# A change to a kernel

A Trainium2 kernel in raw Bass. Each change is traced through the code before it is run; then its result is given, and at the end why.

## The inputs

From the reference program:

~~~python
D_MODEL = 1024
BATCH = 1
SEQ = 512
DEPTH = 2
DEC_BATCH = 8
DEC_SEQ = 1
PAST_LEN = 2048
PAGE_SIZE = 128
N_EVEN = (DEPTH + 1) // 2
N_ODD = DEPTH // 2
D_FF = ((8 * D_MODEL // 3 + 127) // 128) * 128
RMS_EPS = 1e-6
ROPE_THETA = 10000.0
CHUNK = 128
Q_BLOCK = 128
RET_HEADS = 4
RET_DK = D_MODEL // 8
RET_DV = D_MODEL // 4
SSM_HEADS = 16
SSM_HEAD_DIM = 64
SSM_D_INNER = SSM_HEADS * SSM_HEAD_DIM
SSM_STATE = 64
SSM_GROUPS = 2
CONV_W = 4
CONV_DIM = SSM_D_INNER + 2 * SSM_GROUPS * SSM_STATE
HYB_IN = 2 * RET_HEADS * RET_DK + 2 * RET_HEADS * RET_DV + SSM_D_INNER + CONV_DIM + SSM_HEADS
HYB_MIX = RET_HEADS * RET_DV + SSM_D_INNER
MLA_HEADS = 16
Q_LORA = 512
KV_LORA = 256
QK_NOPE = 64
QK_ROPE = 32
V_DIM = 64
MLA_IN = Q_LORA + KV_LORA + QK_ROPE
MLA_SCALE = (QK_NOPE + QK_ROPE) ** -0.5
kernel_name = 'hybrid_retention_ssd_mla_macaron_step'
~~~

The reference program's inputs, by name, type and shape:

~~~text
x_prompt: float32 [1, 512, 1024]
x_sample: float32 [8, 1, 1024]
state_ret: float32 [1, 8, 4, 128, 256]
state_ssm: float32 [1, 8, 16, 64, 64]
state_conv: float32 [1, 8, 3, 1280]
cache_ckv: float32 [1, 160, 128, 256]
cache_krope: float32 [1, 160, 128, 32]
page_table: int32 [8, 16]
norm_ffn1: float32 [2, 1024]
ffn1_w_in: float32 [2, 1024, 5632]
ffn1_w_out: float32 [2, 2816, 1024]
norm_mix: float32 [2, 1024]
norm_ffn2: float32 [2, 1024]
ffn2_w_in: float32 [2, 1024, 5632]
ffn2_w_out: float32 [2, 2816, 1024]
hyb_w_in: float32 [1, 1024, 5392]
hyb_w_out: float32 [1, 2048, 1024]
hyb_conv_w: float32 [1, 4, 1280]
hyb_conv_b: float32 [1, 1280]
hyb_dt_bias: float32 [1, 16]
hyb_a_log: float32 [1, 16]
hyb_d_skip: float32 [1, 16]
hyb_norm_w: float32 [1, 1024]
mla_w_in: float32 [1, 1024, 800]
mla_q_norm_w: float32 [1, 512]
mla_kv_norm_w: float32 [1, 256]
mla_w_uq: float32 [1, 512, 1536]
mla_w_uk: float32 [1, 256, 16, 64]
mla_w_uv: float32 [1, 256, 16, 64]
mla_w_o: float32 [1, 1024, 1024]
final_norm_w: float32 [1024]
~~~

## The kernel

This version passes the check below. Parts that the changes do not touch are left out, as marked.

~~~python
import numpy as np
import concourse.bass as bass
from concourse import mybir
from contextlib import ExitStack
F32 = mybir.dt.float32
F32R = mybir.dt.float32r
I32 = mybir.dt.int32
ALU = mybir.AluOpType
ACT = mybir.ActivationFunctionType
AX = mybir.AxisListType
RMAX = bass.bass_isa.ReduceOp.max
P = 128
D = 1024
KD = D // P
# ... lines 15 to 17 left out
TH = T // 2
# ... lines 19 to 30 left out
MH, NOPE, ROPE, VD = 16, 64, 32, 64
# ... lines 32 to 34 left out
R = 4
# ... lines 36 to 38 left out
V_COLS = 176
# ... lines 40 to 49 left out
    def step(self, name, chunks=0, unused=0):
        s = self.n % 2
        self.set_of[name], self.turn_of[name] = s, self.turns[s]
        self.turns[s] += 1
        self.n += 1
        self.first[name], self.count[name] = len(self.chunks), chunks + unused
        for c in range(chunks):
            self.chunks.append((name, c == chunks - 1, True))
        for c in range(unused):
            self.chunks.append((name, False, False))
        self.order.append(name)
# ... lines 61 to 67 left out
def make_plan(phases):
    plan = Plan()
# ... lines 70 to 77 left out
    while len(plan.chunks) % R or len(plan.chunks) < 0:
        plan.chunks.append(("pad", False, False))
    for _ in range(R):
# ... lines 81 to 86 left out
def hyb_steps(plan):
# ... lines 88 to 95 left out
    plan.step("ret sT")
    for p in range(NS // 2):
        plan.step(("ret outer", p))
        plan.step(("hin", 8 + p), 4)
        plan.step(("ret y", p))
    plan.step(("ret norm", 0))
    plan.step(("ret norm", 1))
    for g in HIN_REST:
        plan.step(("hin", g), 4)
    plan.step(("hin", 21), 2)
    plan.step("ssm dtT")
    plan.step("ssm xT0")
    plan.step("ssm xT1")
    plan.step("ssm BT")
    plan.step("ssm sums")
    for c in range(NTT):
        plan.step(("ssm sc", c))
        if c:
            plan.step(("ssm y", c - 1))
        plan.step(("ssm D", c))
    plan.step(("ssm y", NTT - 1))
    plan.step("ssm sT")
    plan.step("ssm dec")
    plan.step(("ssm outer", 0))
# ... lines 120 to 127 stand in the diff
    plan.step(("min", 1), 4)
    plan.step(("min", 2), 4)
    plan.step(("min", 3), 2)
    plan.step("mla cnorm")
    for g in range(8):
        plan.step(("uq", g), 2)
    plan.step("smp qlat")
    for g in range(4):
        plan.step(("uk", g), 1)
    plan.step(("smp S", 0))
    for g in range(2):
        plan.step(("uv", g), 2)
    plan.step(("smp S", 1))
    plan.step(("att S", 0))
    for h in range(MH + 1):
        if h + 1 < MH:
            plan.step(("att S", h + 1))
        plan.step(("att TO", h))
    plan.step("smp T")
    plan.step("att OT0")
    plan.step("smp O")
    plan.step("att OT1")
    for g in range(4):
        plan.step(("wo", g), 4)
def program(nc, io, phases=PHASES):
    plan = make_plan(phases)
    NCH = len(plan.chunks)
# ... lines 155 to 162 left out
    XT, _ = sb("residual", [P, KD, T])
    XH, XH_OFF = sb("x_high", [P, KD, T], F32R)
    XL, XL_OFF = sb("x_low", [P, KD, T], F32R)
    WRAW, _ = sb("w_raw", [P, R, CW])
    WH, WH_OFF = sb("w_high", [P, R, CW], F32R)
    WL, _ = sb("w_low", [P, R, CW], F32R)
    RSTD, _ = sb("rstd", [P, T])
    SQS, SQS_OFF = sb("square_sums", [P, 2, T])
    SQT, SQT_OFF = sb("squares", [P, 2, T])
    RCP = at("rcp", [P, T], SQT_OFF)
    VT, VT_OFF = sb("variance", [P, T])
    GU, GU_OFF = sb("gate_up", [P, 2, 2, T])
    SGT, SG_OFF = sb("silu_gate", [P, 2, T])
    HT, HT_OFF = sb("hidden", [P, 2, T])
    PV, _ = sb("vectors", [P, V_COLS])
    CON, _ = sb("constants", [P, 5, P])
    REGION = cursor[0]
    IDENT, ONES, UPTO, AFTER, NEGM = (CON[:, i, :] for i in range(5))
    HH = at("hidden_high", [P, KF, T], REGION, F32R)
    HL = at("hidden_low", [P, KF, T], REGION + KF * T * 4, F32R)
    PS = nc.alloc_psum_tensor("psum", [P, 8, 512], F32)
    stack = ExitStack()
    sem = lambda name: stack.enter_context(nc.semaphore(name))
    w_loaded = [sem(f"w_loaded{i}") for i in range(R)]
    w_high = sem("w_high_done")
    w_split = sem("w_split_done")
# ... lines 189 to 195 stand in the diff
    rcp_done, rstd_done = sem("rcp_done"), sem("rstd_done")
    silu_done, hid_done = sem("silu_done"), sem("hidden_done")
    hh_done, hl_done = sem("hidden_high_done"), sem("hidden_low_done")
    dve_seq, act_seq, pool_seq = sem("dve_seq"), sem("act_seq"), sem("pool_seq")
    out_stored = sem("outputs_stored")
    y_done = sem("y_done")
    def bank0(step):
        return 4 * plan.set_of[step]
    def acc(step, banks=4):
        return PS[:, bank0(step):bank0(step) + banks, 0:TH]
    def halves(ap):
        return ap.rearrange("p (b t) -> p b t", b=2)
    def wait_full(eng, step, i=None):
        n = plan.turn_of[step] + 1
        eng.wait_ge(acc_full[plan.set_of[step]], n if i is None else n + i)
    def wait_free(eng, step, i=None):
        n = plan.turn_of[step] + 1
        eng.wait_ge(acc_free[plan.set_of[step]], n if i is None else n + i)
    def acquire(pe, step, i=None):
        n = plan.turn_of[step]
        if n:
            pe.wait_ge(acc_free[plan.set_of[step]], n if i is None else n + i)
    nn_of = {}
    for n, ph in enumerate(phases):
# ... lines 220 to 227 left out
    def slot_free(eng, n, i=None, used=0, split=0):
        if n < R:
            return
        step, last, real = plan.chunks[n - R]
        if not real:
            eng.wait_ge(w_split, n - R + 1 if i is None else split * i + (n - R + 1))
        elif last:
            wait_full(eng, step, i)
        else:
            k = plan.used_through(n - R)
            eng.wait_ge(w_used, k if i is None else used * i + k)
    def split_high(act, n, i=None, used=0, split=0, per_slot=0):
        slot = n % R
        k = 16 * (n // R + 1)
        act.wait_ge(w_loaded[slot], k if i is None else 16 * per_slot * i + k)
        slot_free(act, n, i, used, split)
        nc.scalar.activation(WH[:, slot, :], WRAW[:, slot, :], ACT.Copy).then_inc(w_high, 1)
    def split_low(dve, n, i=None, per=0):
        slot = n % R
        dve.wait_ge(w_high, n + 1 if i is None else per * i + (n + 1))
        nc.vector.tensor_tensor(WL[:, slot, :], WRAW[:, slot, :], WH[:, slot, :].bitcast(F32),
                                ALU.subtract).then_inc(w_split, 1)
    def gemm(pe, step, mtiles, ktiles, rhs, i=None, split=0, before_k=None, cols=TH):
        acquire(pe, step, i)
        first, b0 = plan.first[step], bank0(step)
        blocks = [(k, m) for k in range(ktiles) for m in range(mtiles)]
        for c in range((len(blocks) + 3) // 4):
            n = first + c
            slot = n % R
            pe.wait_ge(w_split, n + 1 if i is None else split * i + (n + 1))
            for j, (k, m) in enumerate(blocks[4 * c:4 * c + 4]):
                if before_k and m == 0:
                    before_k(k)
                wh, wl = (w[:, slot, j * P:(j + 1) * P] for w in (WH, WL))
                xh, xl = rhs(k)
                for w, x, start, stop in ((wh, xh, k == 0, False), (wh, xl, False, False),
                                          (wl, xh, False, k == ktiles - 1)):
                    for half in range(2):
                        mm = nc.tensor.matmul(PS[:, b0 + 2 * m + half, 0:cols], w,
                                              x[:, half * cols:(half + 1) * cols], start=start, stop=stop)
            if 4 * c + 4 >= len(blocks):
                mm.then_inc(acc_full[plan.set_of[step]], 1)
            else:
                mm.then_inc(w_used, 1)
    def x_rhs(k):
        return XH[:, k, :], XL[:, k, :]
    def pe_stats(pe, step, nn):
        pe.wait_ge(squares_added, 4 * (nn + 1))
        b0 = bank0(step)
        for q in range(4):
            for j in range(2):
                mm = nc.tensor.matmul(PS[:, b0 + q, TH:TH + TQ], ONES, SQS[:, j, q * TQ:(q + 1) * TQ],
                                      start=j == 0, stop=j == 1)
        mm.then_inc(stats_full, 1)
    def first_wait(pe, nn):
        return lambda k: pe.wait_ge(xl_done, KD * nn + k + 1)
    e = Shared()
    e.AFTER, e.GU, e.GU_OFF, e.IDENT, e.NEGM, e.ONES = AFTER, GU, GU_OFF, IDENT, NEGM, ONES
    e.PS, e.PV, e.REGION, e.RSTD, e.SQS_OFF = PS, PV, REGION, RSTD, SQS_OFF
    e.SQT_OFF, e.UPTO, e.VT_OFF, e.WH, e.WH_OFF, e.WL = SQT_OFF, UPTO, VT_OFF, WH, WH_OFF, WL
    e.XH, e.XH_OFF, e.XL, e.acc, e.acc_free = XH, XH_OFF, XL, acc, acc_free
    e.acc_full, e.acquire, e.at, e.bank0, e.first_wait = acc_full, acquire, at, bank0, first_wait
    e.gemm, e.halves, e.io, e.nc, e.nn_of = gemm, halves, io, nc, nn_of
    e.out_stored, e.pe_stats, e.phases, e.plan, e.sem = out_stored, pe_stats, phases, plan, sem
    e.w_split, e.w_used, e.wait_free, e.wait_full, e.x_rhs = w_split, w_used, wait_free, wait_full, x_rhs
    hy = hyb_parts(e) if "hyb" in phases else None
    ml = mla_parts(e) if "mla" in phases else None
    block = stack.enter_context(nc.Block())
    @block.sync
    def _(sp):
        def chunk(n):
            if n >= R:
# ... lines 300 to 306 stand in the diff
            if n1 // R - n0 // R > 1:
                with sp.Fori(n0 // R, n1 // R) as i:
                    for s in range(R):
                        sp.wait_ge(w_split, R * i + (s + 1 - R))
                        sp.dma_start(WRAW[:, s, :], io["weights"][bass.ds(R * i + s, 1)]
                                     .rearrange("a p n -> (a p) n")).then_inc(w_loaded[s], 16)
# ... lines 313 to 318 stand in the diff
            weight_chunks(0, None)
        for s in range(R):
            sp.wait_ge(w_loaded[s], 16 * (NCH // R))
    @block.tensor
    def _(pe):
        def ffn(f):
            nn = nn_of[f]
            gemm(pe, (f, "in", 0), 2, KD, x_rhs, before_k=first_wait(pe, nn))
            pe_stats(pe, (f, "in", 0), nn)
            gemm(pe, (f, "in", 1), 2, KD, x_rhs)
            with pe.Fori(0, (KF - 2) // 2) as i:
                for g in (2, 3):
                    gemm(pe, (f, "in", g), 2, KD, x_rhs, i, 8)
            done = KF * (ffn_index[f] + 1)
            h_rhs = lambda k: (HH[:, k, :], HL[:, k, :])
            for g in (0, 1):
                gemm(pe, (f, "out", g), 2, KF, h_rhs,
# ... lines 336 to 342 stand in the diff
            elif ph == "hyb":
                hy.pe(pe)
            else:
                ml.pe(pe)
        acquire(pe, "final stats")
        pe_stats(pe, "final stats", NN)
    @block.scalar
    def _(act):
        ahead = [0]
        def splits(k):
# ... lines 353 to 362 stand in the diff
                act.wait_ge(squares_added, q)
            if nn and pair == 0:
                act.wait_ge(rstd_done, nn)
            nc.scalar.activation(SQT[:], XT[:, 2 * pair:2 * pair + 2, :], ACT.Square).then_inc(squares_done, 1)
        def highs(nn, pair):
            for m in range(2):
                t = 2 * pair + m
                nc.scalar.activation(XH[:, t, :], XT[:, t, :], ACT.Copy,
                                     scale=PV[:, norm_col[nn] + t:norm_col[nn] + t + 1]).then_inc(xh_done, 1)
        def stats(nn):
            act.wait_ge(rcp_done, nn + 1)
            nc.scalar.activation(RSTD[:], RCP[:], ACT.Sqrt).then_inc(rstd_done, 1)
        def silu(f, g, i=None):
            wait_free(act, (f, "in", g), i)
            nc.scalar.activation(SGT[:, g % 2, :], GU[:, g % 2, 0, :], ACT.Silu).then_inc(silu_done, 1)
        def hidden_high(f, g, i=None):
            n = KF * ffn_index[f] + g + 1
            act.wait_ge(hid_done, n if i is None else 2 * i + n)
            out = HH[:, g, :] if i is None else HH[:, bass.ds(2 * i + g, 1), :]
            src = HT[:, g % 2, :] if i is None else HT[:, g % 2:g % 2 + 1, :]
            nc.scalar.activation(out, src, ACT.Copy).then_inc(hh_done, 1)
        def ffn(f):
            nn = nn_of[f]
            for g in (0, 1):
# ... lines 387 to 390 left out
                if g:
                    splits(1)
                else:
                    wait_stored(act, f)
                hidden_high(f, g)
                if g:
                    splits(1)
            base = ahead[0]
            with act.Fori(0, (KF - 2) // 2) as i:
                for g in (2, 3):
                    n = base + 4 * (g - 2)
                    go = lambda m: split_high(act, m, i, 6, 8, 2)
                    go(n)
                    go(n + 1)
                    silu(f, g, i)
                    go(n + 2)
                    hidden_high(f, g, i)
                    go(n + 3)
            ahead[0] += 4 * (KF - 2)
            for g in range(4):
                splits(10)
                wait_free(act, (f, "out", g))
                squares(nn + 1, g)
# ... lines 414 to 424 stand in the diff
            if ph in FFNS:
                ffn(ph)
            elif ph == "hyb":
                hy.act(act, env)
            else:
                ml.act(act, env)
        stats(NN)
    @block.vector
    def _(dve):
        ahead = [0]
        seq = [0]
        def splits(k):
            for _ in range(k):
                split_low(dve, ahead[0])
                ahead[0] += 1
        def link(ins):
            seq[0] += 1
            ins.then_inc(dve_seq, 1)
            dve.wait_ge(dve_seq, seq[0])
        def lows(nn, pair):
            for m in range(2):
                t = 2 * pair + m
                dve.wait_ge(xh_done, KD * nn + t + 1)
                nc.vector.scalar_tensor_tensor(XL[:, t, :], XT[:, t, :],
                                               PV[:, norm_col[nn] + t:norm_col[nn] + t + 1],
                                               XH[:, t, :].bitcast(F32), ALU.mult,
                                               ALU.subtract).then_inc(xl_done, 1)
        def stats(step, nn):
            dve.wait_ge(stats_full, nn + 1)
            b0 = bank0(step)
            link(nc.vector.tensor_scalar(VT[:].rearrange("p (q t) -> p q t", q=4), PS[:, b0:b0 + 4, TH:TH + TQ],
# ... lines 456 to 458 left out
        def rstd4():
            return halves(RSTD[:]).unsqueeze(1).broadcast_to([P, 2, 2, TH])
# ... lines 461 to 468 left out
        def product(f, g, i=None):
            n = KF * ffn_index[f] + g + 1
            dve.wait_ge(silu_done, n if i is None else 2 * i + n)
            nc.vector.tensor_tensor(HT[:, g % 2, :], SGT[:, g % 2, :], GU[:, g % 2, 1, :],
                                    ALU.mult).then_inc(hid_done, 1)
        def hidden_low(f, g, i=None):
            n = KF * ffn_index[f] + g + 1
            dve.wait_ge(hh_done, n if i is None else 2 * i + n)
            if i is None:
# ... lines 478 to 482 left out
        def residual(step, pair, scale):
            wait_full(dve, step)
            x = XT[:, 2 * pair:2 * pair + 2, :].rearrange("p m (b t) -> p (m b) t", b=2)
            nc.vector.scalar_tensor_tensor(x, acc(step), scale, x, ALU.mult,
                                           ALU.add).then_inc(acc_free[plan.set_of[step]], 1)
        def ffn(f):
# ... lines 489 to 493 left out
                gate_up(f, g)
                if g:
                    splits(1)
                product(f, g)
                if g:
                    splits(1)
                else:
                    wait_stored(dve, f)
                hidden_low(f, g)
            base = ahead[0]
            with dve.Fori(0, (KF - 2) // 2) as i:
                for g in (2, 3):
                    n = base + 4 * (g - 2)
                    split_low(dve, n, i, 8)
                    split_low(dve, n + 1, i, 8)
                    gate_up(f, g, i)
                    split_low(dve, n + 2, i, 8)
                    product(f, g, i)
                    split_low(dve, n + 3, i, 8)
                    hidden_low(f, g, i)
            ahead[0] += 4 * (KF - 2)
            for g in range(4):
                splits(10)
                residual((f, "out", g), g, 0.5)
# ... lines 518 to 528 stand in the diff
            if ph in FFNS:
                ffn(ph)
            elif ph == "hyb":
                hy.dve(dve, env)
            else:
                ml.dve(dve, env)
        stats("final stats", NN)
        for t in range(KD):
            nc.vector.scalar_tensor_tensor(XT[:, t, :], XT[:, t, :], PV[:, V_FINAL + t:V_FINAL + t + 1],
# ... lines 538 to 546 stand in the diff
                if pair == 0:
                    pool.wait_ge(squares_done, q + 1)
                    nc.gpsimd.tensor_copy(SQS[:], SQT[:]).then_inc(squares_added, 1)
                else:
                    pool.wait_ge(squares_done, q + 1)
                    pool.wait_ge(squares_added, q)
                    nc.gpsimd.tensor_tensor(SQS[:], SQS[:], SQT[:], ALU.add).then_inc(squares_added, 1)
        norm_sums(0)
        stores = [0]
        env = Shared()
        env.norm_sums, env.stores = norm_sums, stores
        for ph in phases:
            if ph in FFNS:
                norm_sums(nn_of[ph] + 1)
            elif ph == "hyb":
                hy.pool(pool, env)
            else:
                ml.pool(pool, env)
        for t in range(KD):
            pool.wait_ge(y_done, t + 1)
            pool.dma_start(io["y"][:, t, :], XT[:, t, :]).then_inc(out_stored, 16)
            stores[0] += 1
        pool.wait_ge(out_stored, 16 * stores[0])
    stack.close()
# ... lines 571 to 583 left out
def lay_out(q, phases=PHASES):
# ... lines 585 to 607 left out
    w.append(np.zeros(((-n) % R + R, P, CW), f))
# ... lines 609 to 616 left out
    vectors = np.concatenate([columns(v) for v in vec] + [rows(a["hyb_dt_bias"][0]), rows(a["hyb_a_log"][0]),
                                                          kend.astype(f)], 1)
    i = np.arange(P)
    constants = np.stack([np.eye(P), np.ones((P, P)), i[:, None] <= i[None], i[:, None] > i[None],
                          np.where(i[None] <= i[:, None], 0.0, NEG)], 1).astype(f)
    tile = lambda m: np.ascontiguousarray(m.reshape(-1, P, m.shape[-1]).transpose(1, 0, 2))
    out = {"weights": np.concatenate(w, 0), "x": tile(x.T), "vectors": vectors, "constants": constants}
# ... lines 624 to 635 left out
def hyb_parts(e):
    nc, io, plan, at, sem, PS = e.nc, e.io, e.plan, e.at, e.sem, e.PS
    REGION, GU_OFF = e.REGION, e.GU_OFF
    IDENT, ONES, UPTO, AFTER, PV, RSTD = e.IDENT, e.ONES, e.UPTO, e.AFTER, e.PV, e.RSTD
    acc, bank0, halves = e.acc, e.bank0, e.halves
    wait_full, wait_free, acquire = e.wait_full, e.wait_free, e.acquire
    full = lambda step: e.acc_full[plan.set_of[step]]
    free = lambda step: e.acc_free[plan.set_of[step]]
    nn = e.nn_of["hyb"]
    before = e.phases[nn - 1] if nn else None
# ... lines 646 to 662 left out
    SQB = at("ret_squares", [P, 8, T], GU_OFF)
# ... lines 664 to 707 left out
    yg_done, ysq_done, yv_done, yr_done = sem("y_gated_done"), sem("y_squares_done"), sem("y_rcp_done"), sem("y_rstd_done")
# ... lines 709 to 711 left out
    def pe(pe):
        last = None
        def transposes(step, items, waits):
            acquire(pe, step)
# ... lines 716 to 720 left out
            mm.then_inc(full(step), 1)
# ... lines 722 to 736 left out
        for h in range(RH):
            step = ("ret S", h)
            acquire(pe, step)
# ... lines 740 to 743 left out
            mm.then_inc(full(step), 1)
            step2 = ("ret O", h)
            acquire(pe, step2)
# ... lines 747 to 760 left out
            mm.then_inc(full(step2), 1)
# ... lines 762 to 764 left out
        for p in range(NS // 2):
            step = ("ret outer", p)
            acquire(pe, step)
# ... lines 768 to 775 left out
            mm.then_inc(full(step), 1)
            hin(8 + p)
            step2 = ("ret y", p)
            acquire(pe, step2)
# ... lines 780 to 787 left out
            mm.then_inc(full(step2), 1)
        for n in range(2):
            step = ("ret norm", n)
            acquire(pe, step)
            pe.wait_ge(sq_done, n + 1)
            b = bank0(step)
            for hh in range(2):
                for half in range(2):
                    for m in range(2):
                        mm = nc.tensor.matmul(PS[:, b + 2 * hh + half, 0:TH], ONES,
                                              SQB[:, 4 * n + 2 * hh + m, half * TH:(half + 1) * TH],
                                              start=m == 0, stop=m == 1)
            mm.then_inc(full(step), 1)
# ... lines 801 to 814 left out
        step = "ssm sums"
        acquire(pe, step)
# ... lines 817 to 820 left out
        nc.tensor.matmul(PS[:, b, 64:128], ONES, la, start=True, stop=True).then_inc(full(step), 1)
        def ssm_scores(c):
            tok = slice(c * P, (c + 1) * P)
            step = ("ssm sc", c)
            acquire(pe, step)
            b = bank0(step)
            for g in range(2):
                rows = slice(64 * g, 64 * g + 64)
# ... lines 829 to 833 left out
            mm.then_inc(full(step), 1)
        def ssm_decays(c):
            step = ("ssm D", c)
            acquire(pe, step)
# ... lines 838 to 842 left out
            mm.then_inc(full(step), 1)
        def ssm_values(c):
            step = ("ssm y", c)
            acquire(pe, step)
# ... lines 847 to 853 left out
            for h in range(SH):
# ... lines 855 to 857 left out
                if c:
                    rows = slice(64 * g, 64 * g + 64)
                    mm = nc.tensor.matmul(out, SST[rows, (h % 8) * SHD:(h % 8 + 1) * SHD], CS[rows, h % 8, :],
                                          start=False, stop=True)
            mm.then_inc(full(step), 1)
# ... lines 863 to 871 left out
        step = "ssm dec"
        acquire(pe, step)
        wait_free(pe, "ssm sT")
        b = bank0(step)
        for g in range(2):
            mm = nc.tensor.matmul(PS[64 * g:64 * g + 64, b, 0:64].rearrange("p (b h) -> p b h", b=8),
                                  ONES[0:NS, 0:64], DECX[:, :, 8 * g:8 * g + 8], start=True, stop=True)
        mm.then_inc(full(step), 1)
        for k in range(2):
            step = ("ssm outer", k)
            acquire(pe, step)
            b = bank0(step)
            for j in range(4):
                for g in range(2):
                    mm = nc.tensor.matmul(PS[64 * g:64 * g + 64, b + j, :], BM[:, 4 * k + j, 64 * g:64 * g + 64],
                                          XDS[:, g * 512:(g + 1) * 512], start=True, stop=True)
            mm.then_inc(full(step), 1)
        step = "ssm ys"
        acquire(pe, step)
        wait_free(pe, ("ssm outer", 1))
        b = bank0(step)
        for k in range(NS):
            mm = nc.tensor.matmul(PS[0:2 * NS, b, :], CM[:, k, :], SSS[:, k, :], start=k == 0, stop=k == NS - 1)
        mm.then_inc(full(step), 1)
# ... lines 896 to 916 stand in the diff
            e.gemm(pe, ("hout", g), 2, 16, mixed, before_k=ready if g == 0 else None)
    def act(act, a):
        def silu_pair(step, x):
            wait_free(act, step)
            nc.scalar.activation(x, x, ACT.Silu).then_inc(gs_done, 1)
        a.splits(4)
        a.stats(nn)
        for g in range(1, 8):
            a.splits(4)
        for v in range(2):
            step = f"ret vT{v}"
            wait_full(act, step)
            b = bank0(step)
            for t in range(4):
                ins = nc.scalar.activation(VTOK[:, :, (4 * v + t) * P:(4 * v + t + 1) * P],
                                           PS[:, b + t, :].rearrange("p (j e) -> p j e", j=NTT), ACT.Copy)
            ins.then_inc(free(step), 1)
        for h in range(RH):
            step = ("ret O", h)
            wait_full(act, step)
            b = bank0(step)
            nc.scalar.activation(OB[:, 2 * h:2 * h + 2, 0:NP_], PS[:, b:b + 2, :], ACT.Copy)
            nc.scalar.activation(RST[:, h, :], PS[:, b + 2, 0:RDV], ACT.Copy).then_inc(free(step), 1)
# ... lines 940 to 943 left out
        for n in range(2):
            wait_free(act, ("ret y", 3))
            nc.scalar.activation(SQB[:, 4 * n:4 * n + 4, :], OB[:, 4 * n:4 * n + 4, :], ACT.Square).then_inc(sq_done, 1)
# ... lines 947 to 952 left out
        for g in HIN_REST:
# ... lines 954 to 959 left out
            else:
# ... lines 961 to 963 left out
                for m in range(2):
                    c = 2 * (g - 16) + m
                    w0 = PV[:, V_CONVW + c:V_CONVW + c + 1]
                    bias = PV[:, V_CONVB + c:V_CONVB + c + 1]
# ... lines 968 to 978 left out
        a.splits(2)
        nc.scalar.activation(DA[:, 0, :], PV[:, V_ALOG:V_ALOG + SH], ACT.Exp)
        act.wait_ge(dt_abs, 1)
        nc.scalar.activation(DE[:], DE[:], ACT.Exp, scale=-1.0).then_inc(dt_exp, 1)
        step = "ssm sums"
        wait_full(act, step)
        nc.scalar.activation(DX[:, 0, :], LA[:, 4, :], ACT.Exp)
        nc.scalar.activation(DEX[:].rearrange("p a b -> p (a b)"), PS[:, bank0(step), 0:128],
                             ACT.Exp).then_inc(free(step), 1)
        for c in range(NTT):
            step = ("ssm sc", c)
            wait_full(act, step)
            if c:
                wait_free(act, ("ssm sc", c - 1))
            b = bank0(step)
            nc.scalar.activation(CBE[:], PS[:, b + 2:b + 4, :].rearrange("p a b -> p (a b)"),
                                 ACT.Exp).then_inc(cbe_done, 1)
            step = ("ssm D", c)
            wait_full(act, step)
            if c:
                wait_full(act, ("ssm y", c - 1))
            b = bank0(step)
            nc.scalar.activation(EM[:].rearrange("p h i -> p (h i)"), PS[:, b:b + 4, :].rearrange("p a b -> p (a b)"),
# ... lines 1002 to 1007 stand in the diff
            act.wait_ge(yn_done, t // 4 + 1)
# ... lines 1009 to 1015 stand in the diff
        wait_full(act, ("hout", 3))
        for g in range(4):
            a.highs(nn + 1, g)
    def dve(dve, a):
        link = a.link
        def rstd_pair(step, out, signal=True):
            wait_full(dve, step)
            for m in range(2):
                ins = nc.vector.tensor_tensor(halves(out[:, m, :]), acc(step)[:, 2 * m:2 * m + 2, :], halves(RSTD[:]), ALU.mult)
            ins.then_inc(free(step), 1)
        def rotate(g):
            step = ("hin", g)
            wait_full(dve, step)
            for m in range(2):
                t = 2 * g + m
                dst = (QT if t < 4 else KT)[:, t % 4, :]
                scale = 1.0 if t < 4 else RDK ** -0.5
                src = acc(step)[:, 2 * m:2 * m + 2, :]
                stt = lambda out, i0, i1: nc.vector.scalar_tensor_tensor(halves(out), i0, scale, halves(i1),
                                                                         ALU.mult, ALU.mult)
                if t >= 2:
                    dve.wait_ge(rot_done, t - 1)
                stt(dst, src, CT[:])
# ... lines 1039 to 1059 left out
        step = "ret kT"
        wait_full(dve, step)
        b = bank0(step)
        nc.vector.tensor_tensor(KTOK[:], PS[:, b:b + 4, :].rearrange("p a (j d) -> p (a j) d", d=P),
                                PV[:, V_KEND:V_KEND + 16].unsqueeze(2).broadcast_to([P, 16, P]),
# ... lines 1065 to 1074 left out
        step = "ret sT"
# ... lines 1076 to 1099 left out
        for n in range(2):
            step = ("ret norm", n)
# ... lines 1102 to 1122 left out
        for g in HIN_REST:
# ... lines 1124 to 1145 left out
            for m in range(2):
                c = 2 * (g - 16) + m
                cr = CR[:, 2 * (g % 2) + m, :]
                w = [PV[:, V_CONVW + XBC * k + c:V_CONVW + XBC * k + c + 1] for k in range(CONV_W)]
# ... lines 1150 to 1167 left out
        step = ("hin", 21)
        wait_full(dve, step)
        nc.vector.tensor_tensor(halves(DTR[:]), PS[0:SH, bank0(step):bank0(step) + 2, 0:TH], halves(RSTD[0:SH, :]),
                                ALU.mult).then_inc(free(step), 1)
        a.splits(2)
        step = "ssm dtT"
# ... lines 1174 to 1176 left out
        bias = PV[:, V_DTB:V_DTB + SH]
# ... lines 1178 to 1205 left out
        step = "ssm BT"
        wait_full(dve, step)
        nc.vector.tensor_copy(BTOK[:].rearrange("p c n -> p (c n)"), PS[:, bank0(step), :]).then_inc(free(step), 1)
        def ssm_values(c):
            tok = slice(c * P, (c + 1) * P)
            step = ("ssm y", c)
            b = bank0(step)
            for t in range(8):
                nc.vector.scalar_tensor_tensor(XS[:, t, tok], XS[:, t, tok], PV[:, V_DSKIP + t:V_DSKIP + t + 1],
# ... lines 1215 to 1217 left out
            else:
                for g in range(2):
                    rows = slice(64 * g, 64 * g + 64)
# ... lines 1221 to 1226 left out
        for c in range(NTT):
            tok = slice(c * P, (c + 1) * P)
# ... lines 1229 to 1248 left out
        step = "ssm sT"
        link(nc.vector.memset(CM[:], 0.0))
        for g in range(2):
            rows = slice(64 * g, 64 * g + 64)
# ... lines 1253 to 1263 left out
        step = "ssm dec"
# ... lines 1265 to 1269 left out
            s = SSS[:, 4 * k:4 * k + 4, :].rearrange("p b (h d) -> p (b h) d", d=SHD)
            link(nc.vector.tensor_tensor(s, s, DECB[:, 32 * k:32 * k + 32].unsqueeze(2).broadcast_to([P, 32, SHD]), ALU.mult))
        for k in range(2):
            step = ("ssm outer", k)
            wait_full(dve, step)
            s = SSS[:, 4 * k:4 * k + 4, :]
            nc.vector.tensor_tensor(s, s, PS[:, bank0(step):bank0(step) + 4, :], ALU.add).then_inc(free(step), 1)
        step = "ssm ys"
        wait_full(dve, step)
        nc.vector.tensor_copy(YB[:], PS[0:2 * NS, bank0(step), :]).then_inc(free(step), 1)
        step = "ssm yT"
        wait_full(dve, step)
        b = bank0(step)
        for t in range(8):
            ins = nc.vector.scalar_tensor_tensor(XS[:, t, NP_:T], XS[:, t, NP_:T], PV[:, V_DSKIP + t:V_DSKIP + t + 1],
                                                 PS[:, b, 2 * NS * (t % 4) + t // 4:2 * NS * (t % 4 + 1):2],
                                                 ALU.mult, ALU.add)
        ins.then_inc(free(step), 1)
        wait_free(dve, step)
        dve.wait_ge(gs_done, 8)
        nc.vector.tensor_tensor(XS[:], XS[:], ZS[:], ALU.mult).then_inc(yg_done, 1)
        step = "ssm norm"
        wait_full(dve, step)
        nc.vector.tensor_scalar(V2[:].rearrange("p m (b t) -> p (m b) t", b=2), acc(step), 1.0 / 512, EPS, ALU.mult,
# ... lines 1294 to 1299 stand in the diff
            nc.vector.tensor_tensor(y, y, RT2[:, g:g + 1, :].broadcast_to([P, 4, T]), ALU.mult).then_inc(yn_done, 1)
        for t in range(8):
            dve.wait_ge(yh_done, t + 1)
# ... lines 1303 to 1309 stand in the diff
            a.lows(nn + 1, g)
    def pool(pool, a):
        def store(dst, src):
            pool.dma_start(dst, src).then_inc(e.out_stored, 16)
            a.stores[0] += 1
        if before:
            wait_full(pool, (before, "out", 3))
        pool.dma_start(CT[:], io["ret_cos"]).then_inc(loaded, 16)
        pool.dma_start(SN[:], io["ret_sin"]).then_inc(loaded, 16)
        pool.dma_start(SEG[:], io["ret_decays"]).then_inc(loaded, 16)
        wait_free(pool, ("ret S", 3))
        pool.dma_start(S0[0][:], io["state_ret"][:, 0:2]).then_inc(s0_loaded[0], 16)
        wait_free(pool, ("ret O", 3))
        pool.dma_start(S0[1][:], io["state_ret"][:, 2:4]).then_inc(s0_loaded[1], 16)
        store(io["ret_p"], RST[:])
        for p in range(NS // 2):
            wait_free(pool, ("ret outer", p))
            pool.dma_start(io["ret_s"][:, 2 * p:2 * p + 2], S0[p % 2][:]).then_inc(s0_stored[p % 2], 16)
            if p < 2:
                pool.wait_ge(s0_stored[p % 2], 16)
                wait_full(pool, ("ret y", p))
                pool.dma_start(S0[p % 2][:], io["state_ret"][:, 2 * p + 4:2 * p + 6]).then_inc(s0_loaded[p % 2], 16)
        for s in range(2):
            pool.wait_ge(s0_stored[s], 32)
        wait_full(pool, ("ret norm", 1))
        pool.dma_start(SCI[:], io["state_conv"]).then_inc(conv_loaded, 16)
        pool.wait_ge(out_ready, 1)
        store(io["conv_p"], CPO[:])
        store(io["conv_s"], CSO[:])
# ... lines 1339 to 1359 left out
        pool.dma_start(SSS[:], io["state_ssm"]).then_inc(sss_loaded, 16)
        wait_free(pool, ("ssm y", 3))
        store(io["ssm_p"], SST[:])
        wait_free(pool, ("ssm outer", 1))
        store(io["ssm_s"], SSS[:])
# ... lines 1365 to 1369 left out
def lay_out_hyb(a, tile, gamma):
# ... lines 1371 to 1374 left out
    pos = np.concatenate([np.arange(NP_), np.full(NS, PAST)]).astype(f)
# ... lines 1376 to 1390 left out
    ssm = lambda s, n: s.reshape(2, SST_N, n, 8, SHD).transpose(2, 0, 3, 1, 4).reshape(1, n, SH, SST_N, SHD)
# ... lines 1392 to 1395 left out
def mla_parts(e):
    nc, io, plan, at, sem, PS = e.nc, e.io, e.plan, e.at, e.sem, e.PS
    REGION, GU_OFF = e.REGION, e.GU_OFF
    IDENT, ONES, NEGM, PV, RSTD = e.IDENT, e.ONES, e.NEGM, e.PV, e.RSTD
    acc, bank0, halves = e.acc, e.bank0, e.halves
    wait_full, wait_free, acquire = e.wait_full, e.wait_free, e.acquire
    full = lambda step: e.acc_full[plan.set_of[step]]
    free = lambda step: e.acc_free[plan.set_of[step]]
    nn = e.nn_of["mla"]
    before = e.phases[nn - 1] if nn else None
# ... lines 1406 to 1464 left out
    def sp(sp, weight_chunks):
        def load(what, q, pages=range(HALF), i=None, wait=None):
            n, k = q * HALF + pages[0], len(pages)
            at_ = PGT[0:1, n:n + k] if i is None else PGT[0:1, bass.ds(NPG * i + n, k)]
            numbers = nc.values_load_multi_w_load_instructions(at_, [mybir.EngineType.SP], min_val=0,
                                                               max_val=N_PHYS - 1)[1]
            for pg, idx in zip(pages, numbers):
                if wait and pg == 0:
                    wait()
                if what == "rows":
                    sp.dma_start(NAT[q % 2][:, pg, :], io["cache_rows"][bass.ds(idx, 1)]
                                 .rearrange("a p n -> (a p) n")).then_inc(n_loaded[q % 2], 16)
                else:
                    tb = TB_FIRST if q == 1 else TB[q % 2]
                    sp.dma_start(tb[:, pg, :], io["cache_features"][bass.ds(idx, 1)]
# ... lines 1480 to 1482 left out
        sp.wait_ge(loaded, 32)
        if before:
            wait_full(sp, (before, "out", 3))
        sp.wait_ge(kr_done, 2)
# ... lines 1487 to 1491 left out
        wait_full(sp, ("uq", 7))
        n = plan.first[("uv", 0)]
        for c in range(R):
            weight_chunks(n + c, n + c + 1)
            load("features", 1, range(2 * c, 2 * c + 2))
        weight_chunks(n + R, n + 2 * R)
        load("rows", 0)
        load("features", 2, wait=lambda: wait_full(sp, ("smp S", 0)))
        load("rows", 1, wait=lambda: wait_full(sp, ("uv", 1)))
        load("features", 3, wait=lambda: wait_full(sp, ("smp S", 1)))
        with sp.Fori(0, (2 * NS - 4) // 2) as i:
            for q in (2, 3):
                load("features", q + 2, i=i, wait=lambda: wait_full(sp, ("att TO", q - 1), 2 * i))
                load("rows", q, i=i)
        for q in (2 * NS - 2, 2 * NS - 1):
            load("rows", q, wait=lambda: wait_full(sp, ("att TO", q - 1)))
        weight_chunks(n + 2 * R, None)
    def pe(pe):
        def transposes(step, items, waits=()):
            acquire(pe, step)
# ... lines 1512 to 1516 left out
            mm.then_inc(full(step), 1)
# ... lines 1518 to 1522 left out
        step = "mla cnorm"
        acquire(pe, step)
        pe.wait_ge(lsq_done, 3)
        b = bank0(step)
        for which, tiles in enumerate((range(4), range(4, 6))):
            for half in range(2):
                for t in tiles:
                    mm = nc.tensor.matmul(PS[:, b + 2 * which + half, 0:TH], ONES, SQC[:, t, half * TH:(half + 1) * TH],
                                          start=t == tiles[0], stop=t == tiles[-1])
        mm.then_inc(full(step), 1)
# ... lines 1533 to 1535 left out
        step = "smp qlat"
        acquire(pe, step)
# ... lines 1538 to 1544 left out
        mm.then_inc(full(step), 1)
# ... lines 1546 to 1559 left out
        def smp_sums(bank, s):
            pe.wait_ge(sp_done, s + 1)
            pe.wait_ge(sl_done, s + 1)
            nc.tensor.matmul(bank[:, SV0 + 2 * MH:SV0 + 3 * MH], ONES, LSUM[:], start=True, stop=True)
            nc.tensor.matmul(bank[:, SV0 + 3 * MH:SV0 + 4 * MH], ONES[0:1, :], SPB[s % 2][0:1, NPG, :],
# ... lines 1565 to 1576 left out
        def first_scores(q):
            step = ("smp S", q)
            acquire(pe, step)
# ... lines 1580 to 1584 left out
            mm.then_inc(full(step), 1)
# ... lines 1586 to 1590 left out
        for g in range(2):
            step = ("uv", g)
            acquire(pe, step)
            b = bank0(step)
            for ct in range(2):
                n = plan.first[step] + ct
                pe.wait_ge(e.w_split, n + 1)
                for tt in range(NTT):
                    kh, kl = (k[:, ct, tt * P:(tt + 1) * P] for k in (CKH, CKL))
                    wh, wl = e.WH[:, n % R, :], e.WL[:, n % R, :]
                    for k, w, st, sp_ in ((kh, wh, ct == 0, False), (kh, wl, False, False), (kl, wh, False, ct == 1)):
                        mm = nc.tensor.matmul(PS[:, b + tt, :], k, w, start=st, stop=sp_)
                mm.then_inc(e.w_used if ct == 0 else full(step), 1)
        first_scores(1)
        def scores(h):
            step = ("att S", h)
            acquire(pe, step)
# ... lines 1608 to 1615 left out
            mm.then_inc(full(step), 1)
        scores(0)
        for h in range(MH + 1):
# ... lines 1619 to 1621 left out
            acquire(pe, step)
# ... lines 1623 to 1648 left out
            mm.then_inc(full(step), 1)
# ... lines 1650 to 1654 left out
        step = "smp T"
        acquire(pe, step)
        wait_free(pe, ("att TO", MH))
        smp_turned(PS[:, bank0(step) + 3, :]).then_inc(full(step), 1)
        out_transposes(0)
        step = "smp O"
        acquire(pe, step)
# ... lines 1662 to 1668 left out
        mm.then_inc(full(step), 1)
# ... lines 1670 to 1673 left out
    def act(act, a):
        for g in range(2):
# ... lines 1676 to 1680 left out
            for m in range(2):
                t = 2 * g + m
                nc.scalar.activation(XQH[:, t, :], CQF[:, t, :], ACT.Copy,
                                     scale=PV[:, V_QNORM + t:V_QNORM + t + 1]).then_inc(xqh_done, 1)
# ... lines 1685 to 1705 left out
        def exps(h):
# ... lines 1707 to 1712 left out
            for it in range(NTT):
                n0 = block_of(it, 0) * P
                ins = nc.scalar.activation(PB[h % 2][:, n0:n0 + (it + 1) * P], PS[:, b + it, 0:(it + 1) * P], ACT.Exp,
# ... lines 1716 to 1727 left out
        a.splits(R)
# ... lines 1729 to 1735 left out
        for g in range(4):
            a.splits(2)
            wait_free(act, ("wo", g))
            a.squares(nn + 1, g)
            a.splits(2)
        wait_full(act, ("wo", 3))
        for g in range(4):
            a.highs(nn + 1, g)
    def dve(dve, a):
# ... lines 1745 to 1752 left out
        for g in range(2):
# ... lines 1754 to 1759 left out
            for m in range(2):
                t = 2 * g + m
                dve.wait_ge(xqh_done, t + 1)
                nc.vector.scalar_tensor_tensor(XQL[:, t, :], CQF[:, t, :], PV[:, V_QNORM + t:V_QNORM + t + 1],
# ... lines 1764 to 1770 left out
        step = ("min", 3)
        wait_full(dve, step)
        nc.vector.tensor_tensor(halves(KRX[64:128, :]), PS[64:128, bank0(step):bank0(step) + 2, 0:TH],
# ... lines 1774 to 1780 left out
        step = "mla cnorm"
        wait_full(dve, step)
        b = bank0(step)
        nc.vector.tensor_scalar(halves(V2[:, 0, :]), PS[:, b:b + 2, 0:TH], 1.0 / QL, EPS, ALU.mult, ALU.add)
        nc.vector.tensor_scalar(halves(V2[:, 1, :]), PS[:, b + 2:b + 4, 0:TH], 1.0 / KVL, EPS, ALU.mult,
# ... lines 1786 to 1789 left out
        for t in range(2):
            nc.vector.scalar_tensor_tensor(CKF[:, t, :], CKF[:, t, :], PV[:, V_KVNORM + t:V_KVNORM + t + 1], R2[:, 1, :],
# ... lines 1792 to 1804 left out
        step = "smp qlat"
# ... lines 1806 to 1900 left out
        step = "smp T"
        wait_full(dve, step)
        smp_out(PS[:, bank0(step) + 3, :], NS - 1).then_inc(free(step), 1)
        a.splits(R)
# ... lines 1905 to 1923 left out
    def pool(pool, a):
# ... lines 1925 to 1930 left out
        pool.dma_start(TABR[:], io["mla_rope"]).then_inc(loaded, 16)
        pool.dma_start(PGT[:], io["page_table"]).then_inc(loaded, 16)
        wait_full(pool, ("min", 3))
        pool.dma_start(WUKT[:], io["w_uk_by_head"]).then_inc(wuk_loaded, 16)
        pool.wait_ge(kr_done, 2)
        nc.gpsimd.tensor_copy(KTT[64:128, :, :], KRT[64:128, 0:NP_].unsqueeze(1).broadcast_to([64, MH, NP_])).then_inc(krr_done, 1)
        store(io["kr"], KRT[64:96, :])
        pool.wait_ge(ckn_done, 2)
        store(io["ckv"], CKF[:])
# ... lines 1940 to 1944 left out
        pool.dma_start(WUV[:], io["w_uv"]).then_inc(wuv_loaded, 16)
# ... lines 1946 to 1948 left out
    parts.pe, parts.act, parts.dve, parts.pool, parts.sp = pe, act, dve, pool, sp
    return parts
def lay_out_mla(a, tile):
    f = np.float32
    pos = np.concatenate([np.arange(NP_), np.full(NS, PAST)]).astype(f)
    half = ROPE // 2
    inv = (np.float32(10000.0) ** (-np.arange(half, dtype=f) / half)).astype(f)
# ... lines 1956 to 1974 left out
def kernel(**inputs):
# ... lines 1976 to 1978 left out
    arrays, io = {}, {}
    for name, a in lay_out(inputs).items():
        arrays[f"in_{name}_dram"] = a
        io[name] = nc.dram_tensor(f"in_{name}_dram", a.shape, mybir.dt.from_np(a.dtype), kind="ExternalInput").ap()
    shapes = outputs()
    for name, shape in shapes.items():
        io[name] = nc.dram_tensor(f"out_{name}_dram", shape, F32, kind="ExternalOutput").ap()
    program(nc, io)
# ... lines 1987 to 1991 left out
~~~

## The check

Each version is built for the chip and then run in the instruction-level simulator with its race detector on. The run must end, and the outputs must be finite and agree with the reference within bounds. A version can fail by a data race, a semaphore race, a deadlock, NaN or inf, wrong values, a read of memory that it has not written, or a refusal by the build. The simulator fills memory that was never written with NaN and refuses most reads of bytes that still belong to an earlier tile.

## Change 1, to the kernel above

~~~diff
--- before.py
+++ after.py
@@ -120,8 +120,9 @@
     plan.step(("ssm outer", 1))
     plan.step("ssm ys")
     plan.step("ssm yT")
+    plan.step(("hout", 0), 8)
     plan.step("ssm norm")
-    for g in range(4):
+    for g in range(1, 4):
         plan.step(("hout", g), 8)
 def mla_steps(plan):
     plan.step(("min", 0), 4)
@@ -189,7 +190,8 @@
     w_used = sem("w_used")
     acc_full = [sem(f"acc_full{i}") for i in range(2)]
     acc_free = [sem(f"acc_free{i}") for i in range(2)]
-    x_loaded, v_loaded = sem("x_loaded"), sem("vectors_loaded")
+    x_loaded = [sem(f"x_loaded{i}") for i in range(4)]
+    v_loaded, c_loaded = sem("vectors_loaded"), sem("constants_loaded")
     squares_done, squares_added = sem("squares_done"), sem("squares_added")
     xh_done, xl_done = sem("x_high_done"), sem("x_low_done")
     stats_full = sem("norm_sums_full")
@@ -300,7 +302,7 @@
                 sp.wait_ge(w_split, n + 1 - R)
             sp.dma_start(WRAW[:, n % R, :], io["weights"][n]).then_inc(w_loaded[n % R], 16)
         def weight_chunks(n0, n1):
-            n1 = NCH if n1 is None else n1
+            n0, n1 = max(n0, R), NCH if n1 is None else n1
             while n0 < n1 and (n0 < R or n0 % R):
                 chunk(n0)
                 n0 += 1
@@ -313,6 +315,10 @@
                 n0 = n1 // R * R
             for n in range(n0, n1):
                 chunk(n)
+        for pair in range(4):
+            tiles = slice(2 * pair, 2 * pair + 2)
+            sp.dma_start(XT[:, tiles, :], io["x"][:, tiles, :]).then_inc(x_loaded[pair], 16)
+            chunk(pair)
         if ml:
             ml.sp(sp, weight_chunks)
         else:
@@ -336,7 +342,7 @@
                      before_k=(lambda k: pe.wait_ge(hl_done, done - KF + k + 1)) if g == 0 else None)
             for g in (2, 3):
                 gemm(pe, (f, "out", g), 2, KF, h_rhs)
-        pe.wait_ge(v_loaded, 32)
+        pe.wait_ge(c_loaded, 16)
         for ph in phases:
             if ph in FFNS:
                 ffn(ph)
@@ -353,10 +359,6 @@
             for _ in range(k):
                 split_high(act, ahead[0])
                 ahead[0] += 1
-        def norm_pair(nn, pair):
-            q = 4 * nn + pair
-            squares(nn, pair)
-            highs(nn, pair)
         def squares(nn, pair):
             q = 4 * nn + pair
             if q:
@@ -414,11 +416,13 @@
                 splits(1)
                 highs(nn + 1, g)
                 splits(1)
-        act.wait_ge(v_loaded, 32)
+        act.dma_start(PV[:], io["vectors"]).then_inc(v_loaded, 16)
+        act.wait_ge(v_loaded, 16)
         for pair in range(4):
-            act.wait_ge(x_loaded, 16)
-            norm_pair(0, pair)
-        splits(R)
+            act.wait_ge(x_loaded[pair], 16)
+            highs(0, pair)
+            splits(R // 4)
+            squares(0, pair)
         env = Shared()
         env.splits, env.squares, env.highs, env.stats = splits, squares, highs, stats
         for ph in phases:
@@ -518,11 +522,11 @@
                 splits(1)
                 splits(1)
                 lows(nn + 1, g)
-        dve.wait_ge(v_loaded, 32)
+        dve.wait_ge(v_loaded, 16)
         for pair in range(4):
-            dve.wait_ge(x_loaded, 16)
+            dve.wait_ge(x_loaded[pair], 16)
             lows(0, pair)
-        splits(R)
+            splits(R // 4)
         env = Shared()
         env.splits, env.lows, env.stats, env.residual, env.link, env.seq = splits, lows, stats, residual, link, seq
         for ph in phases:
@@ -538,9 +542,7 @@
                                            RSTD[:], ALU.mult, ALU.mult).then_inc(y_done, 1)
     @block.gpsimd
     def _(pool):
-        pool.dma_start(PV[:], io["vectors"]).then_inc(v_loaded, 16)
-        pool.dma_start(CON[:], io["constants"]).then_inc(v_loaded, 16)
-        pool.dma_start(XT[:], io["x"]).then_inc(x_loaded, 16)
+        pool.dma_start(CON[:], io["constants"]).then_inc(c_loaded, 16)
         def norm_sums(nn):
             for pair in range(4):
                 q = 4 * nn + pair
@@ -896,21 +898,24 @@
         b = bank0("ssm yT")
         transposes("ssm yT", [(PS[:, b, 2 * NS * t:2 * NS * (t + 1)], YB[:, t * P:(t + 1) * P]) for t in range(4)],
                    [lambda: wait_free(pe, "ssm ys")])
-        step = "ssm norm"
-        acquire(pe, step)
-        pe.wait_ge(ysq_done, 1)
-        b = bank0(step)
-        for g in range(2):
-            for half in range(2):
-                for t in range(4):
-                    mm = nc.tensor.matmul(PS[:, b + 2 * g + half, 0:TH], ONES,
-                                          SQB[:, 4 * g + t, half * TH:(half + 1) * TH], start=t == 0, stop=t == 3)
-        mm.then_inc(full(step), 1)
+        def ssm_norm():
+            step = "ssm norm"
+            acquire(pe, step)
+            pe.wait_ge(ysq_done, 1)
+            b = bank0(step)
+            for g in range(2):
+                for half in range(2):
+                    for t in range(4):
+                        mm = nc.tensor.matmul(PS[:, b + 2 * g + half, 0:TH], ONES,
+                                              SQB[:, 4 * g + t, half * TH:(half + 1) * TH], start=t == 0, stop=t == 3)
+            mm.then_inc(full(step), 1)
         def mixed(k):
             return (M1H[:, k, :], M1L[:, k, :]) if k < 8 else (e.XH[:, k - 8, :], e.XL[:, k - 8, :])
         def ready(k):
             if k == 0:
                 pe.wait_ge(m1l_done, 2)
+            if k == 8:
+                ssm_norm()
             if k >= 8:
                 pe.wait_ge(yl_done, k - 7)
         for g in range(4):
@@ -1002,6 +1007,7 @@
                                  ACT.Exp).then_inc(free(step), 1)
         act.wait_ge(yg_done, 1)
         nc.scalar.activation(SQB[:], XS[:], ACT.Square).then_inc(ysq_done, 1)
+        a.splits(4)
         act.wait_ge(yv_done, 1)
         nc.scalar.activation(RT2[:], V2[:], ACT.Sqrt).then_inc(yr_done, 1)
         for t in range(8):
@@ -1009,7 +1015,7 @@
             nc.scalar.activation(e.XH[:, t, :], XS[:, t, :], ACT.Copy,
                                  scale=PV[:, V_HNORM + t:V_HNORM + t + 1]).then_inc(yh_done, 1)
         for g in range(4):
-            a.splits(6)
+            a.splits(6 if g else 2)
             wait_free(act, ("hout", g))
             a.squares(nn + 1, g)
             a.splits(2)
@@ -1294,6 +1300,7 @@
                                 ALU.add).then_inc(free(step), 1)
         wait_free(dve, step)
         nc.vector.reciprocal(V2[:], V2[:]).then_inc(yv_done, 1)
+        a.splits(4)
         dve.wait_ge(yr_done, 1)
         for g in range(2):
             y = XS[:, 4 * g:4 * g + 4, :]
@@ -1303,7 +1310,7 @@
             nc.vector.scalar_tensor_tensor(e.XL[:, t, :], XS[:, t, :], PV[:, V_HNORM + t:V_HNORM + t + 1],
                                            e.XH[:, t, :].bitcast(F32), ALU.mult, ALU.subtract).then_inc(yl_done, 1)
         for g in range(4):
-            a.splits(6)
+            a.splits(6 if g else 2)
             a.residual(("hout", g), g, 1.0)
             a.splits(2)
         for g in range(4):
~~~

### Trace

1. The hunks in order.
   - Plan: `("hout", 0)` moves in front of `"ssm norm"`, which alters sets, turns and bank halves.
   - Semaphores: `x_loaded` becomes four, and `c_loaded` is added.
   - SP: `weight_chunks` starts at `max(n0, R)`. SP loads XT in four pairs, with chunks 0..3 interleaved.
   - PE waits `c_loaded` for 16 instead of `v_loaded` for 32.
   - ACT: `norm_pair` is removed. ACT issues the PV load, and its first loop becomes highs, one split, squares.
   - DVE: `v_loaded` 16, `x_loaded[pair]`, one split per pair.
   - Pool: loads only CON.
   - PE in the hybrid part: `ssm_norm()` is called from `ready(8)` inside the `hout 0` gemm.
   - ACT: `a.splits(4)` after the SQB square, and `6 if g else 2` later.
   - DVE: `a.splits(4)` after the reciprocal, and `6 if g else 2` later.

2. Sets and turns. Steps alternate sets. If "ssm yT" has set a, then `hout 0` has b, "ssm norm" a, `hout 1` b, `hout 2` a, `hout 3` b. `hout 0` acquires b after "ssm ys", which DVE frees with the `YB` copy. "ssm norm" acquires a after "ssm yT", freed by the last `XS` update. Norm matmuls inside the `hout 0` gemm therefore write the other four banks, and the open accumulation groups of `hout 0` do not share a bank with them. No PSUM conflict arises, and `start` flags clear other banks only. `acc_full` counts are per set, so the nesting does not swap turns either.

3. Startup loads. SP issues the XT pair, then `chunk(pair)`; for n < 4 no wait applies. `weight_chunks(0, ...)` now begins at 4, so chunks 0..3 are not loaded twice. `w_loaded[s]` still gets 16 per chunk. Each `x_loaded[i]` has one DMA and a wait of 16, and the Trainium skill's DMA page says only the full 16 means all data landed. Closed.

4. Are PV and CON written before first use? ACT loads PV from its own queue and waits `v_loaded` 16; DVE waits the same. PE reads `ONES` after `c_loaded` 16. DVE and ACT no longer wait for CON. Printed uses of CON are matmul operands on PE; any DVE or ACT use in the left-out lines would come after PE results that follow the CON wait, as far as the printed order shows. A DMA from the ACT queue is an HWDGE DMA, which that same page allows.

5. ACT first loop. Pair 0: highs signal `xh_done` 1 and 2, chunk 0 is split, then `squares(0,0)` with q = 0 needs nothing. Pair 1: `squares` waits `squares_added` 1, which Pool supplies after `squares_done` 1. Pair 3 waits 3, supplied likewise. DVE: `lows(0,pair)` needs `xh_done` up to 2·pair+2, then `w_high` pair+1; ACT provides both before its squares. The totals are four splits, as `splits(R)` gave. No cycle here.

6. Split totals later. ACT: 4 + 2 + 2 = 8 for g = 0, then 6 + 2 = 8. The old count was 8 for each g. DVE is the same. The counts agree, so only the placing matters.

7. The placing against `hout 0`. With `F = plan.first[("hout", 0)]`, `blocks` has 16·2 = 32 entries in 8 chunks, chunk c holding k = 2c and 2c + 1. The gemm does, per chunk, `pe.wait_ge(w_split, n + 1 ...)` first, and only then, within the block loop, `if before_k and m == 0: before_k(k)`. Block (8, 0) is index 16, which is chunk 4, j = 0. So `ready(8)` and with it `ssm_norm()` come after PE has passed `w_split >= F + 5`.

8. How many chunks can be split by then? A split of chunk n waits in `split_high` for chunk n − 4 to be used: chunk F+4 needs `w_used` from chunk F, a part of `hout 0`. Before `hout 0` begins, at most F..F+3 are split, so `w_split` is at most F + 4. Chunks 0..3 of the gemm can run (k = 0..7), given `m1l_done` 2, whose producers are in left-out lines.

9. ACT side. After `nc.scalar.activation(SQB[:], XS[:], ACT.Square).then_inc(ysq_done, 1)`, ACT runs `a.splits(4)` for chunks F+4..F+7. Those need chunks F..F+3 used, which PE gives. ACT thus raises `w_high` to F + 8 and stops at `yv_done` 1. The ACT placing is sound: nothing in it needs the norm.

10. DVE side. The order is the `yg_done` multiply, then `step = "ssm norm"`, `wait_full(dve, step)`, the `tensor_scalar` into V2, `wait_free`, the reciprocal with `yv_done`, and only then `a.splits(4)`. `split_low` of chunk F+4 is the instruction that raises `w_split` to F + 5. It stands behind `wait_full` of "ssm norm".

11. Could DVE have split F+4 earlier, in left-out lines? `split_low` waits for `w_high` F + 5, which needs chunk F of `hout 0` used. In the version before the change PE ran the norm before any `hout 0` chunk, so such an early split ahead of the DVE norm wait would have hung it; that version passes, and no hunk adds a split on DVE earlier in this part. The startup total stays four. So DVE's `ahead` is at most F + 4 when it reaches the norm wait.

12. The cycle. PE waits at chunk 4 for `w_split >= F + 5`. That increment comes only from DVE's `a.splits(4)`. DVE waits for the `acc_full` turn of "ssm norm". That increment comes only from the last matmul of `ssm_norm()`, which PE issues after its wait. PE's stream is in program order, so neither side moves. ACT then sits on `yv_done` and SP on further `w_split` values.

13. Other places. `ssm_norm()` would still wait `ysq_done` 1, which ACT gives from `yg_done` without need of `hout 0`; harmless. The XH tiles written by ACT for k ≥ 8 are gated by `yl_done`; harmless too, but never reached.

14. Weighing. No data race or unwritten read was found in the startup hunks. The cycle of step 12 holds on every schedule, since each link is a fixed program order and a counted wait. The forecast is a hang in the hybrid part, at chunk 4 of `hout 0`.

Verdict before the run: it deadlocks (chance of passing: 3 in 100).

### Result

The version deadlocked.

~~~text
DeadlockException: Deadlock detected!
simulate(): machine quiescent with 27 timeline(s) still parked — deadlock:
  core 0 I-15052: parked on SemWait { wait: SyncWait { sync_type: semaphore, id: 160, ant_name: Some("y_rcp_done"), wait_mode: sem_ge_imm, wait_value: Some(1), wait_reg: None }, receive_overhead_ns: 8 }
  core 0 I-17293: parked on SemWait { wait: SyncWait { sync_type: semaphore, id: 107, ant_name: Some("acc_full0"), wait_mode: sem_ge_imm, wait_value: Some(48), wait_reg: None }, receive_overhead_ns: 7 }
[cut]
~~~

## Trying a fix

Step 12 names this cycle. The `y_rcp_done` wait for 1 is ACT's `yv_done`; the `acc_full0` wait for 48 is likely DVE's norm wait. The cut message hides PE. DVE's four splits must precede `wait_full`, as ACT's already precede `yv_done`.

~~~diff
--- before.py
+++ after.py
@@ -1295,4 +1295,5 @@
         dve.wait_ge(gs_done, 8)
         nc.vector.tensor_tensor(XS[:], XS[:], ZS[:], ALU.mult).then_inc(yg_done, 1)
+        a.splits(4)
         step = "ssm norm"
         wait_full(dve, step)
@@ -1301,5 +1302,4 @@
         wait_free(dve, step)
         nc.vector.reciprocal(V2[:], V2[:]).then_inc(yv_done, 1)
-        a.splits(4)
         dve.wait_ge(yr_done, 1)
         for g in range(2):
~~~

After `yg_done`, ACT squares and splits F+4..F+7 as PE uses F..F+3, and DVE follows through `w_high`. `w_split` thus reaches F+5 without the norm, so PE can enter `ssm_norm()`. Split totals and slots stay unchanged. The remaining risk is a later fault in the overlapped `hout 0`, such as an `M1H` buffer conflict in left-out lines; the printed order makes that unlikely. Chance of passing: 88 in 100.

The patched version passed the check.

The pass confirms that the cycle is gone; the run was in the simulator, not on a chip. The patch cures the fault and keeps the change. "DVE's four splits must precede `wait_full`" asks too much: with `gemm` and `ready` as they stand, only the first must, since `w_split` at F+5 lets PE reach `ssm_norm()`. The other three could stay behind the reciprocal. The `M1H` remark rests on left-out lines.

## Why change 1 failed

The rule comes from the code: each queue meets its waits in program order, so a callback inside `gemm` inherits every wait the loop has already met. Before the change the norm was issued ahead of all `hout` chunks, so none of their split waits stood in front of it. A chip would hang too, since the Trainium skill's page on debugging hangs counts an unsatisfiable set of semaphore waits among the causes.

The trace in hindsight. The forecast was right. Steps 7 to 12 decided it, and they hold when recounted. Step 4, on users of CON, and step 8, on the producers of `m1l_done`, rested on left-out lines. Step 11 inferred from the earlier version's pass that no earlier vector split exists; the deadlock agrees with that. The pass of the patched version bears out the cycle, and clears the startup hunks only for that check.

To carry over. When work is moved to a later place in a queue, as into a callback inside a chunked matmul loop, check which waits now stand in front of it, and whether an engine that satisfies them is itself waiting, directly or through another engine, for the moved work.
